# A change to a kernel

A Trainium2 kernel in Tile. Each change is traced through the code before it is run; then its result is given, and at the end why.

## The reference

~~~python
import jax, jax.numpy as jnp
from jax import lax
import numpy as np
D_MODEL = 1024
BATCH = 1
SEQ = 512
DEPTH = 1
GDN_HEADS = 8
GDN_DK = 128
GDN_DV = 128
GDN_CONV = 4
GDN_CHUNK = 64
FOX_HEADS = 8
FOX_DH = 128
FOX_BLOCK = 128
D_FF = 4 * D_MODEL
EPS = 1e-6
GDN_QK_W = GDN_HEADS * GDN_DK
GDN_V_W = GDN_HEADS * GDN_DV
FOX_W = FOX_HEADS * FOX_DH
IN_SPLITS = (GDN_QK_W, GDN_QK_W, GDN_V_W, GDN_V_W, GDN_HEADS, GDN_HEADS,
             FOX_W, FOX_W, FOX_W, FOX_HEADS, D_MODEL, D_MODEL)
N_IN = sum(IN_SPLITS)
kernel_name = "hybrid_gdn_fox_gated_merge_block"
def rmsnorm(x, g):
    xf = x.astype(jnp.float32)
    y = xf * lax.rsqrt(jnp.mean(xf * xf, axis=-1, keepdims=True) + EPS)
    return (y * g.astype(jnp.float32)).astype(x.dtype)
def l2norm(x):
    xf = x.astype(jnp.float32)
    return xf * lax.rsqrt(jnp.sum(xf * xf, axis=-1, keepdims=True) + EPS)
def to_heads(x, n_heads):
    b, t, w = x.shape
    return x.reshape(b, t, n_heads, w // n_heads).transpose(0, 2, 1, 3)
def causal_depthwise_conv(x, w):
    k_width = w.shape[0]
    t = x.shape[1]
    xp = jnp.pad(x, ((0, 0), (k_width - 1, 0), (0, 0)))
    y = xp[:, 0:t] * w[0]
    for i in range(1, k_width):
        y = y + xp[:, i:i + t] * w[i]
    return y
def gated_delta_rule_chunked(q, k, v, g, beta):
    b, h, t, dk = q.shape
    dv = v.shape[-1]
    c = GDN_CHUNK
    n = t // c
    q = q.reshape(b, h, n, c, dk)
    k = k.reshape(b, h, n, c, dk)
    v = v.reshape(b, h, n, c, dv)
    g = g.reshape(b, h, n, c)
    beta = beta.reshape(b, h, n, c)
    G = jnp.cumsum(g, axis=-1)
    diff = G[..., :, None] - G[..., None, :]
    tri_incl = jnp.tril(jnp.ones((c, c), dtype=bool))
    tri_strict = jnp.tril(jnp.ones((c, c), dtype=bool), -1)
    decay = jnp.where(tri_incl, jnp.exp(jnp.where(tri_incl, diff, 0.0)), 0.0)
    kk = jnp.einsum('bhncd,bhnsd->bhncs', k, k)
    a_mat = jnp.where(tri_strict, beta[..., None] * kk * decay, 0.0)
    eye = jnp.eye(c, dtype=jnp.float32)
    rhs = jnp.concatenate([v * beta[..., None], k * (beta * jnp.exp(G))[..., None]], axis=-1)
    a_full = jnp.broadcast_to(a_mat + eye, (b, h, n, c, c))
    sol = lax.linalg.triangular_solve(a_full, rhs, left_side=True, lower=True,
                                      unit_diagonal=True)
    value, k_cum = sol[..., :dv], sol[..., dv:]
    attn_intra = jnp.einsum('bhncd,bhnsd->bhncs', q, k) * decay
    q_dec = q * jnp.exp(G)[..., None]
    g_last = G[..., -1:]
    k_dec = k * jnp.exp(g_last - G)[..., None]
    chunk_decay = jnp.exp(g_last[..., 0])
    def step(s, inp):
        value_c, kcum_c, attn_c, qdec_c, kdec_c, dec_c = inp
        v_new = value_c - jnp.einsum('bhcd,bhde->bhce', kcum_c, s)
        o = (jnp.einsum('bhcd,bhde->bhce', qdec_c, s)
             + jnp.einsum('bhcs,bhse->bhce', attn_c, v_new))
        s = s * dec_c[..., None, None] + jnp.einsum('bhcd,bhce->bhde', kdec_c, v_new)
        return s, o
    xs = tuple(jnp.moveaxis(a, 2, 0) for a in (value, k_cum, attn_intra, q_dec, k_dec, chunk_decay))
    s0 = jnp.zeros((b, h, dk, dv), jnp.float32)
    _, o = lax.scan(step, s0, xs)
    return jnp.moveaxis(o, 0, 2).reshape(b, h, t, dv)
def forgetting_attention(q, k, v, log_f):
    t = q.shape[2]
    cum = jnp.cumsum(log_f, axis=-1)
    scale = FOX_DH ** -0.5
    outs = []
    for i in range(t // FOX_BLOCK):
        q0 = i * FOX_BLOCK
        q1 = q0 + FOX_BLOCK
        s = (jnp.einsum('bhqd,bhkd->bhqk', q[:, :, q0:q1], k[:, :, :q1]) * scale
             + cum[:, :, q0:q1, None] - cum[:, :, None, :q1])
        mask = (q0 + jnp.arange(FOX_BLOCK))[:, None] >= jnp.arange(q1)[None, :]
        p = jax.nn.softmax(jnp.where(mask, s, -jnp.inf), axis=-1)
        outs.append(jnp.einsum('bhqk,bhkd->bhqd', p, v[:, :, :q1]))
    return jnp.concatenate(outs, axis=2)
def setup_inputs(seed: int = 0) -> dict:
    key = jax.random.key(seed)
    ks = jax.random.split(key, 20)
    f32 = jnp.float32
    def nrm(k, shape, fan_in):
        return jax.random.normal(k, shape, f32) * (fan_in ** -0.5)
    def gain(k, shape):
        return 1.0 + 0.02 * jax.random.normal(k, shape, f32)
    dt = jnp.exp(jax.random.uniform(ks[5], (DEPTH, GDN_HEADS), f32,
                                    minval=float(np.log(1e-3)), maxval=float(np.log(1e-1))))
    return {
        "x": jax.random.normal(ks[0], (BATCH, SEQ, D_MODEL), f32),
        "norm_mix_g": gain(ks[1], (DEPTH, D_MODEL)),
        "w_in": nrm(ks[2], (DEPTH, D_MODEL, N_IN), D_MODEL),
        "gdn_conv_w": nrm(ks[3], (DEPTH, GDN_CONV, 2 * GDN_QK_W + GDN_V_W), GDN_CONV),
        "gdn_a_log": jnp.log(jax.random.uniform(ks[4], (DEPTH, GDN_HEADS), f32, minval=1.0, maxval=16.0)),
        "gdn_dt_bias": dt + jnp.log(-jnp.expm1(-dt)),
        "gdn_norm_g": gain(ks[6], (DEPTH, GDN_DV)),
        "fox_q_norm_g": gain(ks[7], (DEPTH, FOX_DH)),
        "fox_k_norm_g": gain(ks[8], (DEPTH, FOX_DH)),
        "fox_f_bias": jax.random.uniform(ks[9], (DEPTH, FOX_HEADS), f32, minval=2.0, maxval=6.0),
        "w_proj_gdn": nrm(ks[10], (DEPTH, GDN_V_W, D_MODEL), GDN_V_W),
        "w_proj_fox": nrm(ks[11], (DEPTH, FOX_W, D_MODEL), FOX_W),
        "w_out": nrm(ks[12], (DEPTH, D_MODEL, D_MODEL), D_MODEL),
        "norm_mlp_g": gain(ks[13], (DEPTH, D_MODEL)),
        "w_up": nrm(ks[14], (DEPTH, D_MODEL, D_FF), D_MODEL),
        "w_down": nrm(ks[15], (DEPTH, D_FF, D_MODEL), D_FF),
    }
def reference(x, norm_mix_g, w_in, gdn_conv_w, gdn_a_log, gdn_dt_bias, gdn_norm_g,
              fox_q_norm_g, fox_k_norm_g, fox_f_bias, w_proj_gdn, w_proj_fox, w_out,
              norm_mlp_g, w_up, w_down):
    f32 = jnp.float32
    b, t, _ = x.shape
    split_idx = [int(i) for i in np.cumsum(IN_SPLITS)[:-1]]
    for l in range(DEPTH):
        u = rmsnorm(x, norm_mix_g[l])
        proj = u @ w_in[l]
        (gq, gk, gv, gz, ga, gb, fq, fk, fv, ff, gate_a, gate_b) = jnp.split(proj, split_idx, axis=-1)
        qkv = jax.nn.silu(causal_depthwise_conv(jnp.concatenate([gq, gk, gv], axis=-1), gdn_conv_w[l]))
        cq, ck, cv = jnp.split(qkv, [GDN_QK_W, 2 * GDN_QK_W], axis=-1)
        qh = l2norm(to_heads(cq, GDN_HEADS)) * (GDN_DK ** -0.5)
        kh = l2norm(to_heads(ck, GDN_HEADS))
        vh = to_heads(cv, GDN_HEADS).astype(f32)
        beta = jax.nn.sigmoid(gb.astype(f32)).transpose(0, 2, 1)
        g = (-jnp.exp(gdn_a_log[l].astype(f32))
             * jax.nn.softplus(ga.astype(f32) + gdn_dt_bias[l].astype(f32))).transpose(0, 2, 1)
        o_a = gated_delta_rule_chunked(qh, kh, vh, g, beta).transpose(0, 2, 1, 3)
        z = gz.reshape(b, t, GDN_HEADS, GDN_DV).astype(f32)
        o_a = rmsnorm(o_a, gdn_norm_g[l]) * jax.nn.silu(z)
        y_a = o_a.reshape(b, t, GDN_V_W).astype(x.dtype) @ w_proj_gdn[l]
        fqh = rmsnorm(to_heads(fq, FOX_HEADS), fox_q_norm_g[l]).astype(f32)
        fkh = rmsnorm(to_heads(fk, FOX_HEADS), fox_k_norm_g[l]).astype(f32)
        fvh = to_heads(fv, FOX_HEADS).astype(f32)
        log_f = jax.nn.log_sigmoid(ff.astype(f32) + fox_f_bias[l].astype(f32)).transpose(0, 2, 1)
        o_b = forgetting_attention(fqh, fkh, fvh, log_f).transpose(0, 2, 1, 3)
        y_b = o_b.reshape(b, t, FOX_W).astype(x.dtype) @ w_proj_fox[l]
        merged = jax.nn.sigmoid(gate_a) * y_a + jax.nn.sigmoid(gate_b) * y_b
        h = x + merged @ w_out[l]
        hn = rmsnorm(h, norm_mlp_g[l])
        x = h + jnp.square(jax.nn.relu(hn @ w_up[l])) @ w_down[l]
    return x
_drawn_inputs = setup_inputs
def setup_inputs(seed=0):
    import zlib
    import numpy as np
    out = dict(_drawn_inputs(seed))
    spreads = {}
    factors = {'norm_mix_g': 4.378,
     'gdn_norm_g': 8.0,
     'fox_q_norm_g': 8.0,
     'fox_k_norm_g': 8.0,
     'norm_mlp_g': 12.158}
    for name, (base, spread) in spreads.items():
        noise = np.random.default_rng([zlib.crc32(name.encode()), seed]).standard_normal(out[name].shape)
        drawn = base * np.exp(spread * noise) if base else spread * noise
        out[name] = __import__('jax').numpy.asarray(drawn.astype(out[name].dtype))
    for name, factor in factors.items():
        out[name] = (out[name] * factor).astype(out[name].dtype)
    return out
~~~

## The kernel

This version passes the check below. Parts that the changes do not touch are left out, as marked.

~~~python
from contextlib import ExitStack
import concourse.bass as bass
import concourse.tile as tile
from concourse import mybir
from concourse.masks import (make_identity, make_lower_triangular, make_upper_triangular)
F32 = mybir.dt.float32
F32R = mybir.dt.float32r
AF = mybir.ActivationFunctionType
ALU = mybir.AluOpType
AX = mybir.AxisListType
PSUM = bass.MemoryType.PSUM
DRAM = bass.MemoryType.DRAM
P = 128
T = 512
D = 1024
KT = D // P
H = 8
NCH = T // P
EPS = 1e-6
NPG = 53
NACC = 12
NB21 = 2
LA_MLP = 3
LA_RAW_MLP = 5
PER_UNIT = 2
PIN = (400, 400, 0)
NMM = 3
NZX = 6
DC = 2
IN_AT = 6
LATE = 2
NFW = 2
NWARM = 10
NZ1 = 6
LA_NEW = 7
LA_RAW = 3
LA_SPLIT = 2
INV_STEP = (2500, 900)
def hybrid_block(tc, a, out):
    nc = tc.nc
    ctx = ExitStack()
    cp = ctx.enter_context(tc.tile_pool(name="cp", bufs=1))
    pgp = ctx.enter_context(tc.tile_pool(name="pgp", bufs=NPG))
    wraw = ctx.enter_context(tc.tile_pool(name="wraw", bufs=3))
    whl = ctx.enter_context(tc.tile_pool(name="whl", bufs=4))
    smp = ctx.enter_context(tc.tile_pool(name="smp", bufs=8))
    drp = ctx.enter_context(tc.tile_pool(name="drp", bufs=1, space=DRAM))
    mix = ExitStack()
    cm = mix.enter_context(tc.tile_pool(name="cm", bufs=1))
    rwp = mix.enter_context(tc.tile_pool(name="rwp", bufs=3))
    atp = mix.enter_context(tc.tile_pool(name="atp", bufs=1))
    sbp = mix.enter_context(tc.tile_pool(name="sbp", bufs=1))
    fxp = mix.enter_context(tc.tile_pool(name="fxp", bufs=2))
    swp = mix.enter_context(tc.tile_pool(name="swp", bufs=2))
    pmm = ctx.enter_context(tc.tile_pool(name="pmm", bufs=NMM, space=PSUM))
    psx = ExitStack()
    pat = psx.enter_context(tc.tile_pool(name="pat", bufs=8 - NMM, space=PSUM))
    n_names = [0]
    def nm(s):
        n_names[0] += 1
        return f"{s}_{n_names[0]}"
    TAGS = {"junk": 2, "proj": 4}
    TAGS_OF = {"relu": "proj", "z": "proj", "sg": "proj", "sq": "junk"}
    FOX_TAGS = ("bias", "p", "pTs")
    def page(dt=F32, s="pg"):
        if s in FOX_TAGS:
            return fxp.tile([P, T], dt, tag=s, name=nm(s))
        tag = TAGS_OF.get(s, s)
        if tag in TAGS:
            return pgp.tile([P, T], dt, tag=tag, name=nm(s), bufs=TAGS[tag])
        return pgp.tile([P, T], dt, tag="pg", name=nm(s))
    KEEP = ("ones", "ident", "c_norm_mlp_g", "ss_h", "r2_h")
    def const(shape, s, dt=F32):
        return (cp if s in KEEP else cm).tile(shape, dt, tag=s, name=s)
    def small(n, s="sm"):
        return smp.tile([P, n], F32, tag="sm", name=nm(s))
    mmfree = [f"mm{i}" for i in range(NMM)]
    def mmps(s="mm", keep=False):
        tag = mmfree.pop(0)
        t = pmm.tile([P, T], F32, tag=tag, name=nm(s), bufs=1)
        if keep:
            return t, tag
        mmfree.append(tag)
        return t
    def atps(s="at"):
        return pat.tile([P, T], F32, tag="at", name=nm(s))
    def v3(ap, n):
        return ap.rearrange("p (a b) -> p a b", a=n)
    def bc(ap, n):
        return ap.unsqueeze(2).to_broadcast(list(ap.shape) + [n])
    def cs(c):
        return slice(c * P, (c + 1) * P)
    mm = nc.tensor.matmul
    vec, act, pool = nc.vector, nc.scalar, nc.gpsimd
    def transposes(src, s):
        pt = atps(s)
        for c in range(NCH):
            nc.tensor.transpose(pt[:, cs(c)], src[:, cs(c)], ident)
        return pt
    tasks = []
    def tick():
        for t in list(tasks):
            try:
                next(t)
            except StopIteration:
                tasks.remove(t)
    def finish(*which):
        while any(t in tasks for t in which):
            tick()
    def start(gen):
        tasks.append(gen)
        return gen
    stores = []
    def store_late(dst, src):
        for _ in range(LATE):
            yield
        nc.sync.dma_start(dst, src)
    seq = [("w_ab", 0)] + [("w_z", i) for i in range(NZ1)]
    seq += [("w_gdn", i) for i in range(12)] + [("w_fox", i) for i in range(12)]
    seq += [("w_z", i) for i in range(NZ1, H)] + [("w_gdn", 12 + i) for i in range(12)]
    NST = 7
    STREAM = [("P1", 0), ("P2", 0), ("P5", 0), ("P1", 1), ("P3", 0), ("P6", 0), ("P2", 1), ("P7", 0), ("P5", 1),
              ("P4", 0), ("P3", 1), ("P6", 1)]
    STREAM += [e for c in range(2, NST)
               for e in (("P1", c), ("P2", c), ("P7", c - 1), ("P5", c), ("P4", c - 1), ("P3", c), ("P6", c))]
    STREAM += [(None, 0), ("P7", NST - 1), (None, 1), ("P4", NST - 1)]
    seq += [(p, ("w_st", c, 0)) if p else ("w_pg", c) for p, c in STREAM]
    seq += [("w_pg", i) for i in range(2, KT)] + [("w_pf", i) for i in range(KT)]
    NC, NSUB = 4, 2
    ORDER = ("P1", "P2", "P5", "P3", "P6", "P7", "P4")
    MLP = [("w_o", 0, p, s_) for p, s_ in (("P1", 0), ("P2", 0), ("P1", 1), ("P2", 1))]
    MLP += [(w, 0, p, s_) for w, ps in (("w_o", ORDER[2:]), ("w_u", ORDER[:2])) for p in ps for s_ in range(NSUB)]
    for c in range(NC):
        more = c + 1 < NC
        MLP += [(w, c_, p, s_) for w, c_, p in (
            ("w_u", c, "P5"), ("w_d", c - 1 if more else -1, "P4"), ("w_u", c, "P3"), ("w_u", c, "P6"), ("w_u", c, "P7"),
# ... lines 137 to 140 left out
    FACTOR = {"P1": (0, None), "P2": (3, None), "P5": (1, "P1"), "P6": (2, "P5"), "P3": (2, None), "P7": (1, "P3"),
              "P4": (3, "P6")}
    seq += [(p, (w, c, s_)) for w, c, p, s_ in MLP]
    raws, units = {}, []
    pos = [0]
    factors = {}
    LONE = [("P7", ("w_d", NC - 1, s_)) for s_ in range(NSUB)]
    begun = {}
    fresh = []
    def begin(n):
        nme, (w, c, s_) = seq[n]
        begun[n] = fresh[s_].tile([P, D], F32, tag="raw", name=nm("draw"))
        nc.sync.dma_start(begun[n], a[w][c, 1, s_])
    def load(n):
        nme, i = seq[n]
        if nme in FACTOR:
            w, c, s_ = i
            q, old = FACTOR[nme]
            if old is None:
                if w == "w_st":
                    raw = (swp if nme == "P1" else wraw).tile([P, D], F32, tag="raw", name=nm("sraw"))
                else:
                    raw = fresh[2 if nme == "P2" else s_].tile([P, D], F32, tag="raw", name=nm("draw"))
                nc.sync.dma_start(raw, a[w][c, q, s_])
            elif (nme, i) in LONE:
                if n not in begun:
                    begin(n)
                raw = begun[n]
                nc.gpsimd.dma_start(raw, a[w][c, 2, s_], accum_op=ALU.add)
            else:
                raw = factors[old, i]
                assert seq.index((old, i)) < len(units)
                nc.gpsimd.dma_start(raw, a[w][c, q, s_], accum_op=ALU.add)
            factors[nme, i] = raw
# ... lines 175 to 177 left out
        raw = wraw.tile([P, D], F32, tag="raw", name=nm("raw"))
# ... lines 179 to 182 left out
    def prefetch_raw(n):
        for m in range(pos[0], min(len(seq), n)):
            if m not in raws:
                load(m)
    def prefetch_new(n):
        for m in range(pos[0], min(len(seq), n)):
            if fresh and m not in raws and seq[m][0] in FACTOR and FACTOR[seq[m][0]][1] is None and seq[m][1][0] != "w_st":
                load(m)
            if seq[m] in LONE and m not in begun:
                begin(m)
    def prefetch_split(n):
        while len(units) < min(len(seq), n):
            raw, cuts = raws[len(units)]
            hi = whl.tile([P, D], F32R, tag="hi", name=nm("hi"))
            if not units:
                h3 = v3(hi[:, 0:512], KT)
                r3 = v3(raw[:, 0:256], KT)
                act.copy(h3[:, :, 0:32], r3)
                vec.tensor_tensor(h3[:, :, 32:64], r3, h3[:, :, 0:32].bitcast(F32), op=ALU.subtract)
                units.append((hi, None))
                continue
            lo = whl.tile([P, D], F32R, tag="lo", name=nm("lo"))
            for c in cuts:
                act.copy(hi[:, c], raw[:, c])
                vec.tensor_tensor(lo[:, c], raw[:, c], hi[:, c].bitcast(F32), op=ALU.subtract)
            units.append((hi, lo))
    def unit(nme):
        n = pos[0]
        assert seq[n][0] == nme, (seq[n], nme)
        pos[0] += 1
        prefetch_split(n + 1 + LA_SPLIT)
        prefetch_raw(n + 1 + LA_RAW)
        prefetch_new(n + 1 + LA_NEW)
        return units[n]
    def dense(nme, rhi, rlo, cols=P):
        hi, lo = unit(nme)
        ps = mmps()
        o = ps[:cols, :]
        for k in range(KT):
            w = hi[:, k * cols:(k + 1) * cols]
            mm(o, w, rhi(k), start=(k == 0), stop=False)
            mm(o, w, rlo(k), start=False, stop=False)
        tick()
        for k in range(KT):
            mm(o, lo[:, k * cols:(k + 1) * cols], rhi(k), start=False, stop=(k == KT - 1))
        return ps
    def split(src, scale=None, dst=None):
        hi, lo = dst or (page(F32R, "hi")[:, :], page(F32R, "lo")[:, :])
        if scale is None:
            act.copy(hi, src)
            vec.tensor_tensor(lo, src, hi.bitcast(F32), op=ALU.subtract)
        else:
            act.activation(hi, src, AF.Copy, scale=scale)
            vec.scalar_tensor_tensor(lo, src, scale, hi.bitcast(F32),
                                     op0=ALU.mult, op1=ALU.subtract)
        return hi, lo
# ... lines 239 to 249 left out
    def small_in(name, shape, eng=None):
        t = const(shape, "c_" + name)
        (eng or nc.sync).dma_start(t, a[name])
        return t
    def small_row(name, n):
        t = const([P, n], "c_" + name)
        nc.sync.dma_start(t, a[name].partition_broadcast(P))
        return t
# ... lines 258 to 283 left out
    def rsq(dst, src):
        pool.tensor_tensor(dst, src, expo[:, 0:src.shape[-1]], op=ALU.pow)
    def sumsq(sqs):
        pss = atps("ss")
        for c in range(NCH):
            mm(pss[:, c * 64:(c + 1) * 64], sqs[:, cs(c)], ones[:, 0:64], start=True, stop=True)
        return pss
    def inv_rms(pss, rs, rb):
        for c in range(NCH):
            vec.tensor_scalar(rs[:, c:c + 1], pss[:, c * 64:c * 64 + 1], 1.0 / D, EPS, op0=ALU.mult, op1=ALU.add)
        rsq(rs, rs)
        yield
        prb = atps("rb")
        for c in range(NCH):
            mm(prb[:, cs(c)], rs[:, c:c + 1].to_broadcast([P, P]), ident, start=True, stop=True)
        act.copy(rb, prb)
    uhi, ulo = [page(F32R, "uhi") for _ in range(KT)], [page(F32R, "ulo") for _ in range(KT)]
    rs = const([P, NCH], "rs")
    rb = const([P, T], "rb")
    def xh(k):
        return xs[k][0]
    def xl(k):
        return xs[k][1]
    def uh(k):
        return uhi[k][:, :]
    def ul(k):
        return ulo[k][:, :]
    xs = []
    early = [(atp, "AT", 4), (sbp, "sub", 2)]
    spots = []
    for pool_, tag, n in early:
        t = pool_.tile([P, n * T], F32R, tag=tag, name=nm("xs"))
# ... lines 316 to 336 left out
    def normalise():
        for k in range(KT):
            pool.tensor_tensor(xt[k], xt[k], rb, op=ALU.mult)
            split(xt[k], mix_g[:, k:k + 1], dst=(uh(k), ul(k)))
            nc.sync.dma_start(ud[k], xt[k])
            if k % 2:
                yield
    ud = drp.tile([KT, P, T], F32, tag="ud", name="ud")
# ... lines 345 to 350 left out
        for part in range(2):
# ... lines 352 to 383 left out
    rowd = drp.tile([3, NCH, H, P], F32, tag="rowd", name="rowd")
    def rowc(t):
        return t[:, :].unsqueeze(1).to_broadcast([P, NCH, H])
# ... lines 387 to 408 left out
        vec.tensor_scalar(beta, beta, 1.0, None, op0=ALU.add)
        vec.reciprocal(beta, beta)
        zz = const([P, NCH, 16], "zz")
        vec.tensor_scalar(zz, ee, 2.0, None, op0=ALU.add)
        vec.reciprocal(zz, zz)
        vec.tensor_tensor(zz, zz, ee, op=ALU.mult)
        vec.tensor_tensor(ee, zz, zz, op=ALU.mult)
# ... lines 416 to 419 left out
        vec.scalar_tensor_tensor(pp, pp, 1.0, zz, op0=ALU.add, op1=ALU.mult)
        vec.tensor_scalar(yy, yy, 0.0, None, op0=ALU.max)
        vec.scalar_tensor_tensor(gf, pp, 2.0, yy, op0=ALU.mult, op1=ALU.add)
# ... lines 423 to 454 left out
    def row_tile(src, v=None):
        t = rwp.tile([P, T], F32, tag="row", name=nm("row"))
        nc.sync.dma_start(v3(t[:, :], NCH) if v else t, src)
        return t
    def row_page(kind, h):
        return row_tile(rowd[kind, :, h, :].partition_broadcast(P), True)
    G = 4
    NI = G * NCH
    B = 32
    ssqa = const([P, NCH, H], "ssqa")
    oad = drp.tile([H, P, T], F32, tag="oad", name="oad")
    zd = drp.tile([H, P, T], F32, tag="zd", name="zd")
    inverted = [False, False]
    obd = drp.tile([H, P, T], F32, tag="obd", name="obd")
    def uppers(shape=(P, NCH, P)):
        return upper[:, :].unsqueeze(1).to_broadcast(list(shape))
    def decays(g, box, after=None):
        while after is not None and after in tasks:
            yield
        hs = range(g * G, g * G + G)
        brs = {}
        for p in range(0, G, DC):
            pds = {}
            for h in hs[p:p + DC]:
                pds[h] = atps("D")
                for j, gg in enumerate((ghi[:, :, :].bitcast(F32), glo)):
                    gu = page(F32R, "gu")
                    pool.tensor_tensor(v3(gu[:, :], NCH), uppers(), bc(gg[:, :, h], P), op=ALU.mult)
                    mm(pds[h], slow, gu, start=(j == 0), stop=(j == 1))
                yield
            for h in hs[p:p + DC]:
                em = page(s="em")
                act.activation(em, pds[h], AF.Exp)
                box[h] = [em]
            yield
            for h in hs[p:p + DC]:
                em = box[h][0]
                pool.tensor_tensor(v3(em[:, :], NCH), v3(em[:, :], NCH), uppers(), op=ALU.mult)
                yield
        for h in hs:
            br = row_page(1, h)
            eb = page(s="eb")
            pool.tensor_tensor(eb, box[h][0], br, op=ALU.mult)
            box[h].append(eb)
            yield
    def project(h, j):
        ps = dense("w_gdn", uh, ul)
        cw = convw[:, h * 3 + j, :]
        y = page(s="conv")
        act.activation(y, ps, AF.Copy, scale=cw[:, 3:4])
        for i in (2, 1, 0):
            s = 3 - i
            vec.scalar_tensor_tensor(y[:, s:], ps[:, :T - s], cw[:, i:i + 1], y[:, s:],
                                     op0=ALU.mult, op1=ALU.add)
        act.activation(y, y, AF.Silu)
        return y
    def squares(src, sums):
        junk = page(s="junk")
        for c in range(NCH):
            act.activation(junk[:, cs(c)], src[:, cs(c)], AF.Square, accum_out=sums[:, c:c + 1])
    def head(h, AT, q, k, v, box, res):
        pk = transposes(k, "ktm")
# ... lines 517 to 519 left out
        vec.tensor_scalar(ss, ss, EPS, None, op0=ALU.add)
        rsq(r, ss)
        vec.tensor_tensor(r2, r, r, op=ALU.mult)
        vec.tensor_tensor(kd, r2, kds[:, :, h], op=ALU.mult)
        vec.tensor_tensor(bv, ss, r, op=ALU.mult)
# ... lines 525 to 534 left out
        yield
        while len(box.get(h, ())) < 2:
            yield
        em, eb = box[h]
# ... lines 539 to 555 left out
        for kind, t in enumerate((k, q, kn, vb, am)):
            start(store_late(res[kind, :, :, hi_, :].rearrange("c p e -> p c e"), v3(t[:, :], NCH)))
    HB = B // 2
    x_id = const([P, B * HB], "x_id")
    def invert(AT, rest, ahead):
# ... lines 561 to 565 left out
        E_ = sbp.tile([P, B * B], F32, tag="sub", name=nm("E"))
        vec.transpose(E_[:, :].rearrange("p (c d i) -> p c d i", c=B, d=2),
                      dg[:, :].rearrange("p (i c) -> p c i", i=NI).unsqueeze(2).to_broadcast([P, B, 2, NI]))
        X_ = page(s="X")
# ... lines 570 to 574 left out
        for j in range(B - 1):
            r, n = B - 1 - j, j // 2 + 1
            tmp = smp.tile([P, 144], F32, tag="tmp", name=nm("tmp"), bufs=2)
# ... lines 578 to 588 left out
        XT = page(s="XT")
# ... lines 590 to 592 left out
        X2 = sbp.tile([P, NI, 64], F32, tag="sub", name=nm("X2"))
# ... lines 594 to 634 left out
                    mm(pt[0:64, s], last[64:128, s], AT[64:128, j0 - 8 + i, 64:128], start=True, stop=True)
                if more:
                    mm(pq[64:128, s], AT[0:64, j0 + i, 64:128], X2[0:64, j0 + i, :], start=True, stop=True)
            if last is not None:
                act.mul(AT[0:64, j0 - 8:j0, 64:128], v3(pt[0:64, :], 8), -1.0)
            if more:
                q6 = page(s="Q6s")
                vec.tensor_copy(q6[64:128, :], pq[64:128, :])
            yield
    vec.transpose(x_id[:, :].rearrange("p (r c) -> p c r", c=HB),
                  blk_id[:, :].unsqueeze(2).to_broadcast([P, B, NI]))
    def fetch(g, hd, kind, c):
        t = page(s="hd")
        nc.sync.dma_start(v3(t[:, :], G), hd[kind, c])
        return [t[:, cs(i)] for i in range(G)]
    outs = []
    def gdn_out(g, c, om, junk):
        hs, s = slice(g * G, (g + 1) * G), cs(c)
        yield
        so = small(12, "sso")
        vec.tensor_reduce(so[:, 0:4], v3(junk[:, :], G), axis=AX.X, op=ALU.add)
        vec.tensor_scalar(so[:, 4:8], ssqa[:, c, hs], EPS, EPS * P * P, op0=ALU.add, op1=ALU.mult)
        vec.tensor_tensor(so[:, 0:4], so[:, 0:4], so[:, 4:8], op=ALU.add)
        vec.tensor_scalar(so[:, 0:4], so[:, 0:4], 1.0 / P, None, op0=ALU.mult)
        rsq(so[:, 8:12], so[:, 0:4])
        pool.tensor_tensor(v3(om[:, :], G), v3(om[:, :], G), bc(so[:, 8:12], P), op=ALU.mult)
        z = page(s="zc")
        nc.sync.dma_start(v3(z[:, :], G), zd[hs, :, s].rearrange("h p e -> p h e"))
        yield
        yield
        pt = transposes(om, "omT")
        vec.scalar_tensor_tensor(z, pt, gdn_g, z, op0=ALU.mult, op1=ALU.mult)
        for _ in range(LATE):
            yield
        nc.sync.dma_start(oad[hs, :, s].rearrange("h p e -> p h e"), v3(z[:, :], G))
    def scan(g, AT, hd, got):
        st = None
        vs, kns, ams = got
        for c in range(NCH):
            s = cs(c)
            if c > 0:
                pw = atps("w")
                for i in range(G):
                    mm(pw[:, cs(i)], ks[i], st[:, cs(i)], start=True, stop=True)
                for i in range(G):
                    r = vs[i]
# ... lines 681 to 691 left out
            if c < NCH - 1:
                pS = atps("S")
                for i in range(G):
                    mm(pS[:, cs(i)], kns[i], vn[:, cs(i)], start=True, stop=True)
                sn = page(s="st")
                if c == 0:
                    vec.tensor_copy(sn, pS)
                else:
                    for i in range(G):
                        vec.scalar_tensor_tensor(sn[:, cs(i)], st[:, cs(i)], dec[:, c, g * G + i:g * G + i + 1],
                                                 pS[:, cs(i)], op0=ALU.mult, op1=ALU.add)
            po = atps("o")
            for i in range(G):
                if c > 0:
                    mm(po[:, cs(i)], qs[i], st[:, cs(i)], start=True, stop=False)
                mm(po[:, cs(i)], ams[i], vn[:, cs(i)], start=(c == 0), stop=True)
            om = page(s="om")
# ... lines 709 to 711 left out
            if c < NCH - 1:
                st = sn
                if c + 1 < NCH - 1:
                    kns = fetch(g, hd, 2, c + 1)
                qs, ams = fetch(g, hd, 1, c + 1), fetch(g, hd, 4, c + 1)
            outs.append(start(gdn_out(g, c, om, junk)))
            yield
    def group_chain(g, AT, hd, heads):
        while any(t in tasks for t in heads):
            yield
        got = []
        yield from invert(AT, INV_STEP[g], lambda: got.extend(fetch(g, hd, kind, 0) for kind in (3, 2, 4)))
        inverted[g] = True
        yield from scan(g, AT, hd, got)
    def gdn_group(g, box):
        AT = atp.tile([P, NI, P], F32, tag="AT", name=nm("AT"))
        hd = drp.tile([5, NCH, P, G, P], F32, tag=f"hd{g}", name=f"hd{g}")
        hts = []
        for i in range(G):
            h = g * G + i
            ys = []
            for j in range(3):
                ys.append(project(h, j))
                tick()
            hts.append(start(head(h, AT, *ys, box, hd)))
        return start(group_chain(g, AT, hd, hts))
    fq = []
    hold = [False]
    taken = [0]
    at = [0]
    rows_of = {}
    def bias_rows(n):
        if n < len(fq) and n not in rows_of:
            rows_of[n] = row_page(2, fq[n][0])
        return rows_of.get(n)
    def fox_worker(after=None):
        while after is not None and not inverted[after]:
            yield
        while taken[0] < H:
            if taken[0] >= len(fq) or hold[0]:
                yield
                continue
# ... lines 754 to 828 left out
    def fox_pair(hp):
        vts = ([], [])
        for pn in range(3):
            us = [unit("w_fox"), unit("w_fox")]
            pg2 = [page(s="fqk"), page(s="fqk")]
            for t2 in range(2):
                ps = mmps("fx")
                for tb in (2 * t2, 2 * t2 + 1):
                    o = ps[:, (tb % 2) * 256:(tb % 2 + 1) * 256]
                    for k in range(KT):
                        w = us[k // 4][0][:, (k % 4) * 256:(k % 4 + 1) * 256]
                        mm(o, uhi[k][:, cs(tb)], w, start=(k == 0), stop=False)
                        mm(o, ulo[k][:, cs(tb)], w, start=False, stop=False)
                    for k in range(KT):
                        mm(o, uhi[k][:, cs(tb)], us[k // 4][1][:, (k % 4) * 256:(k % 4 + 1) * 256], start=False,
                           stop=(k == KT - 1))
                    if tb % 2 == 0:
                        tick()
                if pn < 2:
                    act.copy(pg2[t2], ps)
                else:
                    for j in range(2):
                        (vec.tensor_copy if j else act.copy)(
                            v3(pg2[j][:, 2 * t2 * P:(2 * t2 + 2) * P], 2), v3(ps[:, :], 2)[:, :, cs(j)])
                tick()
            if pn < 2:
                fq.append((2 * hp + pn, pg2, vts[pn]))
            else:
                for v, x in zip(vts, pg2):
                    v += [x[:, cs(c)] for c in range(NCH)]
    def stream(parts, other):
        bank = {}
        def to(c, i, l, b, op=None):
            for f, x in enumerate(parts[c][1](i, l)):
                n = x.shape[-1]
                ps = bank[c, b][0][:, f * n:(f + 1) * n]
                if op is None:
                    act.copy(x, ps)
                else:
                    vec.tensor_tensor(x, x, ps, op=op)
        for p, c in STREAM:
            if p is None:
                other()
                continue
            hi, lo = unit(p)
            b = {"P2": "W", "P5": "V", "P3": "V"}.get(p, "U")
            first = (c, b) not in bank
            if first:
                bank[c, b] = mmps("st", keep=True)
            for t in range(2):
                o = bank[c, b][0][:, t * 256:(t + 1) * 256]
                for x, j in ((hi, 0), (hi, 1), (lo, 0)):
                    for k in range(4):
                        u = uforms[p, k][j]
                        u, w = ((u[:, cs(t)], x[:, k * 256:(k + 1) * 256]) if parts[c][0] else
                                (x[:, (2 * k + t) * P:(2 * k + t + 1) * P], u))
                        mm(o, u, w, start=first and t == 0 and k == 0 and j == 0 and x is hi, stop=x is lo and k == 3,
                           skip_group_check=True)
            done = parts[c][2]
            at[0] = c
            if p == "P1":
                to(c, 0, 0, "U")
            elif p == "P2":
                to(c, 0, 0, "W", ALU.add)
            elif p == "P5":
                to(c, 1, 1, "V")
            elif p == "P3":
                to(c, 0, 1, "V")
            elif p == "P6":
                to(c, 0, 1, "U", ALU.subtract)
            elif p == "P7":
                to(c, 1, 1, "U", ALU.subtract)
                done(1)
            else:
                to(c, 1, 0, "U")
                done(0)
            if p in ("P2", "P3", "P4"):
                mmfree.append(bank[c, b][1])
            tick()
    def fox_chunk(l0, l1):
        ps = {}
        def pages(i, l):
            if (i, l) not in ps:
                ps[i, l] = page(s="fqk")
            return [ps[i, l]]
        def done(l):
            h, v = (l0, l1)[l]
            x = [ps[i, l] for i in range(2)]
            if h is None:
                for j in range(2):
                    v[j].extend(x[tb // 2][:, tb % 2 * 256 + j * P:tb % 2 * 256 + (j + 1) * P] for tb in range(NCH))
            else:
                fq.append((h, x, v))
        return True, pages, done
    def gate_chunk(part, to):
        def pages(i, l):
            while len(to) < 4 * part + 4:
                to.append(page(s="gate"))
            return [x[:, i * 256:(i + 1) * 256] for x in to[4 * part + 2 * l:4 * part + 2 * l + 2]]
        def done(l):
            pass
        return False, pages, done
    gt = start(gates(fps[0]))
    tick()
    tick()
    def zgate(h):
        if h < 2:
            ps = fps[1 + h]
        elif h < NZX:
            ps = dense("w_z", xh, xl)
        else:
            ps = dense("w_z", uh, ul)
        z = page(s="proj")
        if h < NZX:
            vec.tensor_tensor(z, ps, rb, op=ALU.mult)
            ps = z
        act.activation(z, ps, AF.Silu)
        nc.sync.dma_start(zd[h], z)
        tick()
    for h in range(NZ1):
        zgate(h)
    box = {}
    start(decays(0, box, gt))
    fws = [start(fox_worker())]
    ch0 = gdn_group(0, box)
    fox_pair(0)
    fu = start(factors_u())
    fox_pair(1)
    start(decays(1, box, ch0))
    hold[0] = True
    for h in range(NZ1, H):
        zgate(h)
    ch1 = gdn_group(1, box)
    hold[0] = False
    finish(fu)
    fws += [start(fox_worker()) for _ in range(1, NFW)]
    def lst(ts_, j):
        return lambda k: ts_[k][j]
    oa = []
    def outputs_in():
        while at[0] < IN_AT or ch1 in tasks or any(t in tasks for t in (*outs, *fws, *stores)):
            yield
        for n in range(KT):
            act.activation(sga[n], sga[n], AF.Sigmoid)
            oa.append(split(row_tile(oad[n])))
            if n % 2:
                yield
    def outputs_in2():
        for n in range(KT):
            act.activation(mg[n], mg[n], AF.Sigmoid)
            obs.append(split(row_tile(obd[n])))
            yield
    ot = start(outputs_in())
    obs = []
    sga, ma, mg = [], [], []
    def merge_gdn():
        if ot in tasks:
            finish(*fws, ot)
        ps = dense("w_pg", lst(oa, 0), lst(oa, 1))
        n = len(ma)
        vec.tensor_tensor(sga[n], ps, sga[n], op=ALU.mult)
        ma.append(sga[n])
        tick()
    v45, v67 = ([], []), ([], [])
    parts = [fox_chunk((None, v45), (4, v45[0])), fox_chunk((6, v67[0]), (5, v45[1])), fox_chunk((7, v67[1]), (None, v67))]
    parts += [gate_chunk(i, to) for to in (sga, mg) for i in range(2)]
    stream(parts, merge_gdn)
    ot2 = start(outputs_in2())
    while len(ma) < KT:
        merge_gdn()
    finish(ot2)
    mix.close()
    fresh[:] = [wraw, ctx.enter_context(tc.tile_pool(name="draw", bufs=3)),
                ctx.enter_context(tc.tile_pool(name="draw2", bufs=NB21))]
    accp = ctx.enter_context(tc.tile_pool(name="accp", bufs=NACC))
    def accpage(s):
        return accp.tile([P, T], F32, tag="acc", name=nm(s))
    def quarters(s):
        return [{(i, j): page(s=s) for j in range(2) for i in range(2)} for _ in range(NSUB)]
    def of_half(pg_, f):
        return pg_[:, f * 256:(f + 1) * 256]
    class Pinned:
        def __init__(self, eng, pinned):
            self.eng, self.pinned = eng, pinned
        def __getattr__(self, op):
            f = getattr(self.eng, op)
            return (lambda *args, **kw: tc.keep_in_program_order(f(*args, **kw))) if self.pinned[0] else f
    pins = [False], [False], [False]
    pvec, pact, ppe = [Pinned(eng, pin) for eng, pin in zip((vec, act, nc.tensor), pins)]
    later = []
    SUMS = (("P5", "a"), ("P5", "b"), ("P6", "a"), ("P3", "a"), ("P3", "b"), ("P6", "b"), ("P7", "a"), ("P7", "b"),
            ("P4", "a"), ("P4", "b"))
    def form_task(q, res, p, s_, steps):
        if "a" in steps:
            x = {"P1": (0, 0), "P2": (0, 1), "P4": (1, 1)}.get(p)
            if x is not None:
                x = q[x]
            elif p == "P7":
                x = q[1, 0]
                pvec.tensor_tensor(x, q[0, 0], x, op=ALU.subtract)
            else:
                x = accpage("s")
                if p == "P5":
                    pvec.tensor_tensor(x, q[1, 0], q[1, 1], op=ALU.subtract)
                elif p == "P6":
                    pvec.tensor_tensor(x, res["P5", s_, "x"], q[0, 0], op=ALU.subtract)
                else:
# ... lines 1036 to 1039 left out
        if "b" in steps:
# ... lines 1041 to 1043 left out
            res[p, s_] = hi, lo
    def forms_later(qs, res, steps, parts=range(NSUB), front=False):
        new = [(form_task, qs[s_], res, p, s_, st) for p, st in steps for s_ in parts]
        later[:] = new + later if front else later + new
    def cost(task):
        f, *args = task
        if f is count:
            return 0
        return 0 if f is form_task and args[2] in ("P1", "P2", "P4") and args[4] == "a" else 1
    def next_task():
        f, *args = later.pop(0)
        f(*args)
    merged = quarters("m")
    mforms = {}
    for n in range(KT):
        s_, j, f = n // 4, n // 2 % 2, n % 2
        ps = dense("w_pf", lst(obs, 0), lst(obs, 1))
        sg = mg[n]
        vec.tensor_tensor(sg, ps, sg, op=ALU.mult)
# ... lines 1063 to 1071 left out
    pq = ctx.enter_context(tc.tile_pool(name="pq", bufs=8 - NMM, space=PSUM))
    free = [(pq, f"pq{i}") for i in range(8 - NMM)] + [(pmm, tag) for tag in mmfree]
    def bank_new(s):
        pool_, tag = free.pop(0)
        return pool_.tile([P, T], F32, tag=tag, name=nm(s), bufs=1), (pool_, tag)
    def banks_back(key):
        free.extend(back for _, back in banks_of.pop(key))
    LAST = {"U": "P4", "V": "P3", "W": "P2", "X": "P4"}
    BANKS = {"P1": ("U", True), "P2": ("W", True), "P5": ("V", True), "P6": ("U", False), "P3": ("V", False),
             "P7": ("U", False), "P4": ("U", False)}
    accs = [[accpage("acc") for _ in range(2)] for _ in range(NCH)]
    for tb in range(NCH):
# ... lines 1084 to 1086 left out
    def apart(w, c):
        return w == "w_o" or (w, c) == ("w_d", NC - 1)
    def banks(w, c, p, s_):
        b, first = ("X", True) if apart(w, c) and p == "P4" else BANKS[p]
        if first and s_ == 0:
            banks_of[w, c, b] = [bank_new("mlp"), bank_new("mlp")]
        gone = s_ == NSUB - 1 and p == ("P7" if b == "U" and apart(w, c) else LAST[b])
        return [t for t, _ in banks_of[w, c, b]], first, [(banks_back, (w, c, b))] if gone else []
    def tokens_product(c, p, s_, form, ps, first):
        whi, wlo = units[pos[0] - 1]
        shi, slo = form
        for t in range(2):
            for f in range(2):
                wh, wl = whi[:, f * T:(f + 1) * T], wlo[:, f * T:(f + 1) * T]
                k = slice(f * 256 + t * P, f * 256 + (t + 1) * P)
                last = s_ == NSUB - 1 and f == 1
                ppe.matmul(ps[t], shi[:, k], wh, start=first and s_ == 0 and f == 0, stop=False, skip_group_check=True)
                ppe.matmul(ps[t], slo[:, k], wh, start=False, stop=False, skip_group_check=True)
                ppe.matmul(ps[t], shi[:, k], wl, start=False, stop=last, skip_group_check=True)
    def add_task(acc, ps, op, by=None):
        if by is None:
            pvec.tensor_tensor(acc, acc, ps, op=op)
        else:
            pvec.scalar_tensor_tensor(acc, ps, by, acc, op0=ALU.mult, op1=ALU.add)
    def count(w, c, i, l, done):
        n = left[w, c, i, l] = left.get((w, c, i, l), 0) + 1
        if n == (1 if not apart(w, c) and (i, l) == (1, 0) else 2):
            done(i, l)
    def add_product(w, c, p, ps, done):
        add, sub = ALU.add, ALU.subtract
        for i, l, op in {"P1": [(0, 0, add)], "P2": [(0, 0, add)], "P5": [(1, 1, add)], "P3": [(0, 1, add)],
                         "P6": [(0, 1, sub)], "P7": [(1, 1, sub)] + ([(1, 0, add)] if apart(w, c) else []),
                         "P4": [(1, 0, add)]}[p]:
            for t in range(2):
                tb = 2 * i + t
                by = () if w == "w_o" else (r2_h[:, 1 if op == sub else 0, tb:tb + 1],)
                yield (add_task, accs[tb][l], ps[t], op) + by
            yield count, w, c, i, l, done
# ... lines 1125 to 1128 left out
    before = []
    ready = [2, 2]
    def h_done(i, l):
        before.append((turn_h, i, l))
    def squares_h(i, l):
        for t in range(2):
            junk = page(s="junk")
            pact.activation(junk, accs[2 * i + t][l], AF.Square, accum_out=ss_h[:, 2 * i + t, l:l + 1])
    def factor_h():
        r, m = r2_h[:, 0, :], r2_h[:, 1, :]
        pvec.tensor_tensor(r, ss_h[:, :, 0], ss_h[:, :, 1], op=ALU.add)
        pvec.tensor_scalar(r, r, 1.0 / D, EPS, op0=ALU.mult, op1=ALU.add)
        pvec.reciprocal(r, r)
        pvec.tensor_scalar(m, r, -1.0, None, op0=ALU.mult)
# ... lines 1143 to 1175 left out
    def blocks_product(c, p, s_, forms, ps, first):
        whi, wlo = units[pos[0] - 1]
        for j in range(2):
            for f in range(2):
                o = of_half(ps[s_], f)
                for part, wx in ((0, whi), (1, whi), (0, wlo)):
                    for kb in (2 * j, 2 * j + 1):
                        ppe.matmul(o, wx[:, (2 * kb + f) * P:(2 * kb + f + 1) * P], of_half(forms[j][part], kb % 2),
                                   start=first and f == 0 and part == 0 and wx is whi and kb == 0,
                                   stop=wx is wlo and kb == 3, skip_group_check=True)
    def give(i, l):
        for tb in (2 * i, 2 * i + 1):
            nc.sync.dma_start(out[tb][:, l * T:(l + 1) * T], accs[tb][l])
    MADE = {"P2": (("P1", "a"), ("P1", "b")), "P6": (("P2", "a"), ("P2", "b")), "P4": SUMS}
    evicted = []
    for k, (w, c, p, s_) in enumerate(MLP):
# ... lines 1192 to 1198 left out
        pos[0] += 1
        new = range(len(units), min(len(seq), n + 1 + LA_MLP))
        for m in new:
            hi, lo = whl.tile([P, D], F32R, tag="hi", name=nm("hi")), whl.tile([P, D], F32R, tag="lo", name=nm("lo"))
            pact.copy(hi, raws[m][0])
            units.append((hi, lo))
        for f, *args in evicted:
            f(*args)
            used += f is add_task or (f is evict and args[0] in ("P2", "P6", "P7"))
        for m in new:
            hi, lo = units[m]
            pvec.tensor_tensor(lo, raws[m][0], hi[:, :].bitcast(F32), op=ALU.subtract)
        prefetch_raw(n + 1 + LA_RAW_MLP)
        prefetch_new(n + 1 + LA_NEW)
        res = {"w_o": mforms, "w_u": hforms}.get(w) or mlp[c][1]
        needs = [(p, s_)] if w != "w_u" else [(p, j) for j in range(NSUB)]
        while any(k not in res for k in needs) or later and used + cost(later[0]) <= (3 if w == "w_o" else 3 if w == "w_u" and c == 0 else PER_UNIT):
            used += cost(later[0])
            next_task()
        ps, first, gone = banks(w, c, p, s_)
        if w == "w_u":
            if p == "P1" and s_ == 0:
                mlp[c] = quarters("act"), {}
            qs, forms = mlp[c]
            blocks_product(c, p, s_, [hforms[k] for k in needs], ps, first)
            evicted = [(evict, p, qs[s_], ps[s_])]
            if s_ == NSUB - 1 and p in MADE:
                steps = MADE[p]
                if p == "P4" and c == NC - 1:
                    steps = sorted(steps, key=lambda st: ("P5", "P6", "P3", "P7", "P4").index(st[0]))
                evicted.append((forms_later, qs, forms, steps))
        else:
            tokens_product(c, p, s_, res[p, s_], ps, first)
# ... lines 1232 to 1234 left out
    for f, *args in evicted:
        f(*args)
    assert not tasks and pos[0] == len(seq)
    ctx.close()
def _layout(inputs):
    import numpy as np
    f = {k: np.asarray(v) for k, v in inputs.items()}
    c = np.ascontiguousarray
    def units(w):
        n = w.shape[1] // P
        return c(w.reshape(KT, P, n, P).transpose(2, 1, 0, 3).reshape(n, P, D))
    w = f["w_in"][0]
    o = {}
    x = f["x"][0]
    o["xT"] = c(x.T.reshape(KT, P, T))
    ab = np.zeros((D, 32), w.dtype)
    ab[:, 0:16] = w[:, 4096:4112]
    ab[:, 16:24] = w[:, 7184:7192]
    o["w_ab"] = c(ab.reshape(KT, P, 32).transpose(1, 0, 2).reshape(1, P, KT * 32))
    qkv = w[:, 0:3072].reshape(D, 3, H, P).transpose(0, 2, 1, 3).reshape(D, 3072)
    o["w_gdn"] = units(qkv)
    o["conv"] = c(f["gdn_conv_w"][0].reshape(4, 3, H, P).transpose(3, 2, 1, 0).reshape(P, 24, 4))
    fx = w[:, 4112:7184].reshape(D, 3, H, P)
    pan = []
    for hp in range(2):
        for h in (2 * hp, 2 * hp + 1):
            pan.append(np.concatenate([fx[:, 0, h], fx[:, 1, h]], axis=1))
        pan.append(np.concatenate([fx[:, 2, 2 * hp], fx[:, 2, 2 * hp + 1]], axis=1))
    o["w_fox"] = c(np.stack(pan).reshape(6, 2, 4, P, 256).transpose(0, 1, 3, 2, 4).reshape(12, P, D))
    q, k, v = [[fx[:, j, h] for h in range(H)] for j in range(3)]
    st = [np.concatenate(b, axis=1) for b in
          ((v[4], v[5], q[4], k[4]), (q[6], k[6], q[5], k[5]), (q[7], k[7], v[6], v[7]))]
    st += [w[:, n + T * i:n + T * i + T] for n in (7192, 8216) for i in range(2)]
    st = np.stack(st).reshape(7, 2, 4, P, 2, 256)
    o["w_st"] = c(np.stack([st[:, j, :, :, l] for j, l in ((0, 0), (0, 1), (1, 1), (1, 0))], 1)
                  .transpose(0, 1, 3, 2, 4).reshape(7, 4, 1, P, D))
    o["w_z"] = units(w[:, 3072:4096])
    o["w_pg"] = units(f["w_proj_gdn"][0])
    o["w_pf"] = units(f["w_proj_fox"][0])
    quarters = ((0, 0), (0, 1), (1, 1), (1, 0))
    def tokens_quarters(w):
        n = w.shape[0] // D
        wq = w.reshape(n, 2, 2, 2, P, 2, T)
        return c(np.stack([wq[:, :, j, :, :, l] for j, l in quarters], 1).transpose(0, 1, 2, 4, 3, 5)
                 .reshape(n, 4, 2, P, D))
    o["w_o"] = tokens_quarters(f["w_out"][0])
    o["w_d"] = tokens_quarters(f["w_down"][0])
    wq = f["w_up"][0].reshape(2, 2, 2, P, 4, 2, 2, 2, P)
    o["w_u"] = c(np.stack([wq[:, j, :, :, :, :, l] for j, l in quarters], 0)
                 .transpose(4, 0, 5, 3, 1, 2, 6, 7).reshape(4, 4, 2, P, D))
    o["x"] = c(x.reshape(NCH, P, D))
    o["norm_mix_g"] = c(f["norm_mix_g"][0].reshape(KT, P).T)
    o["norm_mlp_g"] = c(f["norm_mlp_g"][0].reshape(KT, P).T)
    o["gdn_a_log"] = c(f["gdn_a_log"][0])
    o["gdn_dt_bias"] = c(f["gdn_dt_bias"][0])
    o["fox_f_bias"] = c(f["fox_f_bias"][0])
    for n in ("gdn_norm_g", "fox_q_norm_g", "fox_k_norm_g"):
        o[n] = c(f[n][0].reshape(P, 1))
    return o
def kernel(**inputs):
    import numpy as np
    import concourse.bacc as _bacc
    from concourse.bass_utils import run_bass_kernel_spmd as _run
    arrays = _layout(inputs)
    nc = _bacc.Bacc("TRN2", target_bir_lowering=False, num_devices=1, dynamic_dma_scratch_size=8192)
    aps = {n: nc.dram_tensor(n, v.shape, mybir.dt.from_np(v.dtype), kind="ExternalInput").ap()
           for n, v in arrays.items()}
    out = nc.dram_tensor("out", (NCH, P, D), F32, kind="ExternalOutput").ap()
    with tile.TileContext(nc, schedule_with_timeline_sim=True) as tc:
        hybrid_block(tc, aps, out)
    r = _run(nc, [arrays], core_ids=[0])
    return np.asarray(r.results[0]["out"]).reshape(1, T, D)
~~~

## The check

Each version is built for the chip and then run in the instruction-level simulator with its race detector on. The run must end, and the outputs must be finite and agree with the reference within bounds. A version can fail by a data race, a semaphore race, a deadlock, NaN or inf, wrong values, a read of memory that it has not written, or a refusal by the build. The simulator fills memory that was never written with NaN and refuses most reads of bytes that still belong to an earlier tile. Tile gives a tile its slot at its first write; tiles of one tag take their slots in the order in which the code first writes them, while other ready work may be reordered; a deadlock over slots is found when the kernel is built.

## Change 1, to the kernel above

~~~diff
--- before.py
+++ after.py
@@ -25,13 +25,14 @@
 PER_UNIT = 2
 PIN = (400, 400, 0)
 NMM = 3
-NZX = 6
+NZX = 4
 DC = 2
-IN_AT = 6
+IN_AT = 7
 LATE = 2
 NFW = 2
 NWARM = 10
-NZ1 = 6
+NZ1 = 4
+NGX = 2
 LA_NEW = 7
 LA_RAW = 3
 LA_SPLIT = 2
@@ -117,8 +118,8 @@
         nc.sync.dma_start(dst, src)
     seq = [("w_ab", 0)] + [("w_z", i) for i in range(NZ1)]
     seq += [("w_gdn", i) for i in range(12)] + [("w_fox", i) for i in range(12)]
-    seq += [("w_z", i) for i in range(NZ1, H)] + [("w_gdn", 12 + i) for i in range(12)]
-    NST = 7
+    seq += [("w_gdn", 12 + i) for i in range(12)]
+    NST = 8
     STREAM = [("P1", 0), ("P2", 0), ("P5", 0), ("P1", 1), ("P3", 0), ("P6", 0), ("P2", 1), ("P7", 0), ("P5", 1),
               ("P4", 0), ("P3", 1), ("P6", 1)]
     STREAM += [e for c in range(2, NST)
@@ -498,7 +499,13 @@
             box[h].append(eb)
             yield
     def project(h, j):
-        ps = dense("w_gdn", uh, ul)
+        if 3 * h + j < NGX:
+            ps = dense("w_gdn", xh, xl)
+            pr = page(s="proj")
+            vec.tensor_tensor(pr, ps, rb, op=ALU.mult)
+            ps = pr
+        else:
+            ps = dense("w_gdn", uh, ul)
         cw = convw[:, h * 3 + j, :]
         y = page(s="conv")
         act.activation(y, ps, AF.Copy, scale=cw[:, 3:4])
@@ -647,7 +654,7 @@
         t = page(s="hd")
         nc.sync.dma_start(v3(t[:, :], G), hd[kind, c])
         return [t[:, cs(i)] for i in range(G)]
-    outs = []
+    outs, zst = [], []
     def gdn_out(g, c, om, junk):
         hs, s = slice(g * G, (g + 1) * G), cs(c)
         yield
@@ -658,6 +665,8 @@
         vec.tensor_scalar(so[:, 0:4], so[:, 0:4], 1.0 / P, None, op0=ALU.mult)
         rsq(so[:, 8:12], so[:, 0:4])
         pool.tensor_tensor(v3(om[:, :], G), v3(om[:, :], G), bc(so[:, 8:12], P), op=ALU.mult)
+        while g and (len(zst) < G or any(t in tasks for t in zst)):
+            yield
         z = page(s="zc")
         nc.sync.dma_start(v3(z[:, :], G), zd[hs, :, s].rearrange("h p e -> p h e"))
         yield
@@ -920,13 +929,16 @@
             else:
                 fq.append((h, x, v))
         return True, pages, done
-    def gate_chunk(part, to):
+    def gate_chunk(part, to, silu=False):
         def pages(i, l):
             while len(to) < 4 * part + 4:
                 to.append(page(s="gate"))
             return [x[:, i * 256:(i + 1) * 256] for x in to[4 * part + 2 * l:4 * part + 2 * l + 2]]
         def done(l):
-            pass
+            for f in range(2 if silu else 0):
+                z = to[2 * l + f]
+                act.activation(z, z, AF.Silu)
+                zst.append(start(store_late(zd[G + 2 * l + f], z)))
         return False, pages, done
     gt = start(gates(fps[0]))
     tick()
@@ -934,15 +946,11 @@
     def zgate(h):
         if h < 2:
             ps = fps[1 + h]
-        elif h < NZX:
+        else:
             ps = dense("w_z", xh, xl)
-        else:
-            ps = dense("w_z", uh, ul)
         z = page(s="proj")
-        if h < NZX:
-            vec.tensor_tensor(z, ps, rb, op=ALU.mult)
-            ps = z
-        act.activation(z, ps, AF.Silu)
+        vec.tensor_tensor(z, ps, rb, op=ALU.mult)
+        act.activation(z, z, AF.Silu)
         nc.sync.dma_start(zd[h], z)
         tick()
     for h in range(NZ1):
@@ -956,8 +964,6 @@
     fox_pair(1)
     start(decays(1, box, ch0))
     hold[0] = True
-    for h in range(NZ1, H):
-        zgate(h)
     ch1 = gdn_group(1, box)
     hold[0] = False
     finish(fu)
@@ -991,6 +997,7 @@
         tick()
     v45, v67 = ([], []), ([], [])
     parts = [fox_chunk((None, v45), (4, v45[0])), fox_chunk((6, v67[0]), (5, v45[1])), fox_chunk((7, v67[1]), (None, v67))]
+    parts.append(gate_chunk(0, [], True))
     parts += [gate_chunk(i, to) for to in (sga, mg) for i in range(2)]
     stream(parts, merge_gdn)
     ot2 = start(outputs_in2())
@@ -1264,11 +1271,12 @@
     q, k, v = [[fx[:, j, h] for h in range(H)] for j in range(3)]
     st = [np.concatenate(b, axis=1) for b in
           ((v[4], v[5], q[4], k[4]), (q[6], k[6], q[5], k[5]), (q[7], k[7], v[6], v[7]))]
+    st.append(w[:, 3584:4096])
     st += [w[:, n + T * i:n + T * i + T] for n in (7192, 8216) for i in range(2)]
-    st = np.stack(st).reshape(7, 2, 4, P, 2, 256)
+    st = np.stack(st).reshape(8, 2, 4, P, 2, 256)
     o["w_st"] = c(np.stack([st[:, j, :, :, l] for j, l in ((0, 0), (0, 1), (1, 1), (1, 0))], 1)
-                  .transpose(0, 1, 3, 2, 4).reshape(7, 4, 1, P, D))
-    o["w_z"] = units(w[:, 3072:4096])
+                  .transpose(0, 1, 3, 2, 4).reshape(8, 4, 1, P, D))
+    o["w_z"] = units(w[:, 3072:3584])
     o["w_pg"] = units(f["w_proj_gdn"][0])
     o["w_pf"] = units(f["w_proj_fox"][0])
     quarters = ((0, 0), (0, 1), (1, 1), (1, 0))
~~~

### Trace

1. Hunks in order.
- Constants: `NZX` 4 (no longer read), `IN_AT` 7, `NZ1` 4, new `NGX = 2`.
- `seq` loses `w_z` 4..7; `NST = 8` lengthens `STREAM` by one chunk of seven units.
- `project`: for `3*h+j < 2` it uses `xh`, `xl`, a "proj" page, and `rb`.
- New list `zst`; `gdn_out` of group 1 yields until four stores are traced.
- `gate_chunk` gains `silu`: Silu in place on "gate" pages (tag "pg"), then a store to `zd[4..7]`.
- `zgate` always uses `xh`/`xl` and `rb`; the second `zgate` loop goes.
- `parts` gains chunk 3 for z.
- `_layout`: `w_st` has 8 chunks, with `w[:, 3584:4096]` at index 3; `w_z` has 4 units.

2. Unit order. `seq`: `w_ab`, `w_z` 0..3, 12 `w_gdn`, 12 `w_fox`, 12 `w_gdn`, `STREAM`. Consumption: `zgate` 0,1 use `fps`; 2,3 call `dense("w_z")`; then `gdn_group(0)`, two `fox_pair`, `gdn_group(1)`. Names match the `assert` in `unit`. `STREAM` has 12 + 6×7 + 4 = 58 entries over c = 0..7, and `parts` has 3 + 1 + 4 = 8. `w_z` has 512/128 = 4 units, indexed 0..3. These counts agree.

3. Columns. gz spans 3072..4096, head h at 3072 + 128h, so heads 4..7 are 3584..4096. Chunk 3 has the same (1024, 512) shape as the others. `pages(i, l)` returns `to[2l:2l+2]`, sliced by token half i; page `2l+f` holds features 256l + 128f on partitions and tokens on the free axis. This is head `G + 2l + f`, the layout that `zgate` writes into `zd[h]`. `uforms` is presumably built from the normalised u, as the sigmoid gates of chunks 4..7 need; `factors_u` is left out. No `rb` is then due. Index and layout close.

4. Are the pages complete at `done(l)`? For l = 1: (1,1) gets P5 copy then P7 subtract; (0,1) gets P3 copy then P6 subtract. `("P6", 3)` precedes `("P7", 3)`, which sits in the c = 4 round and calls `done(1)`. For l = 0: (0,0) gets P1 and P2, (1,0) gets P4, which calls `done(0)`. Every quarter is final before Silu. After `done`, no `to(3, ...)` touches those pages: P4 writes only l = 0. `act.activation(z, z, AF.Silu)` is SBUF to SBUF on ScalarE, a legal form; the tile dependencies place it after the VectorE subtracts and before the store.

5. Is `zd[4..7]` written before it is read? `gdn_out` for g = 1 spins until `len(zst) == 4` and all four `store_late` tasks have left `tasks`, which occurs only after their `dma_start` is traced. The read `zd[hs, :, s]` with hs = 4..8 is thus traced after the writes to the same DRAM tile. The Trainium skill, "DMA: Bandwidth & Descriptors", says a shared queue does not order a read after a write; the order comes from the dependency on tile `zd`. Group 0 reads `zd[0..3]`, written by `zgate` 0..3. Closed by the `while g and ...` line.

6. Does tracing end? `outputs_in` needs `at[0] >= 7` and none of `ch1`, `outs`, `fws` and `stores` left in `tasks`. `at[0]` becomes 7 at `("P1", 7)` but takes 6 at `("P7", 6)` and `("P4", 6)`, ending at 7 after `("P6", 7)`. `(None, 0)` calls `finish(*fws, ot)` only if `ot` is still in `tasks`, and then with `at[0] = 7`. `zst` is full after `("P4", 3)` plus two ticks, far earlier. `sga` (chunks 4, 5) is final at `("P4", 5)` in round 6; `mg` (chunks 6, 7) after the stream. No Python loop hangs.

7. `project` with xs. `xs` views live in `early = [(atp, "AT", 4), (sbp, "sub", 2)]`, both pools with bufs = 1; lines 316 to 336 are left out. The "AT" tile is n·T = 2048 columns, the size of `AT` [P, 16, 128]. In `gdn_group(0)` `AT` is named before the projections, but takes its slot at its first write, inside `head`. `head(0)` starts only after `project(0, 0..2)`; the xs reads are in (0,0) and (0,1), traced earlier. The early tile's release waits on those matmuls, which need only weights and an mm bank. `invert`'s "sub" tile comes later still. No cycle here.

8. Were xs pages reused? The number of dense calls reading xs was 4 (`zgate` 2..5); now it is 2 + 2 = 4, at the same unit positions in `seq` (3..6). Ticks: old `dense` and `zgate` gave two per unit; `dense` plus the `tick()` in `gdn_group` give two. The lifetime of xs ends at the same trace point, with `decays(0)` started two units earlier, gated by `gt`. Any xs parts on "pg" pages are released by their last reader like other tiles.

9. Values in `project`. `ps` is features × tokens, `rb` is [P, T] holding the per-token inverse rms on all partitions, the same product `zgate` used. xs must carry `mix_g` for `zgate` to have been right; that `split` is left out. `vec.tensor_tensor(pr, ps, rb)` has one PSUM input, within the one-input limit in the Trainium skill, "PSUM — Partial Sum Buffer". The conv then reads `pr` and `y`, two SBUF inputs both starting at partition 0, with `cw` also at partition 0, so the same-quadrant rule is met. `rb` is written before `zgate(0)`'s use, earlier in trace. "proj" has 4 slots; on the printed lines its tiles are four z pages, then two `pr`; each z is released by its store, which depends on nothing later.

10. Are uh/ul traced before `project(0, 2)`? It falls at unit index 7, where the old `project(0, 0)` fell, with the same tick count before it. Writes by `normalise` precede it as before.

11. Slot pressure on "pg" (53 slots). Group 1 now starts two units earlier relative to group 0, and `gdn_out(1, c)` may hold `om` while spinning. Group 1's chain needs heads, 31 steps of `invert` and the scan; `("P4", 3)` is about entry 31 of the stream, so the spin is short or absent. Four extra gate pages live until their stores, two from `("P1", 3)` and two from `("P5", 3)`; `sga`/`mg` allocation moves one round later, after fox pages have had more time to free. The peak cannot be summed from the printed lines. `AT` for group 1: `head(4)` writes it only after group 0's scan releases the single slot; previously two `zgate` units lay before group 1 and now none, so `head(4)` could be traced before the last reads of group 0's `AT`. The line `while len(box.get(h, ())) < 2: yield` closes this: `decays(1, box, ch0)` fills `box[4]` only after `ch0` has left `tasks`. Whether the `AT` write lies after that line is in the left-out lines 539 to 555. Heads waiting longer hold more conv pages, which leaves a slot deadlock possible but not shown.

12. Removed block: `zgate` 6, 7 under `hold`; their ticks go, but no task waits on their count, and their `zd` writes are replaced in step 5.

13. Weighing. No fault is certain on the printed lines. The riskiest new access is the read of `zd[4..7]`, closed by `while g and (len(zst) < G or any(t in tasks for t in zst))`. The remaining risk is a "pg" slot deadlock at build. The forecast is a pass.

Verdict before the run: it passes the check (chance of passing: 72 in 100).

### Result

The version passed the check. It also gave the right result on a Trainium2 chip.

## Why change 1 passed

A near version produced NaN or inf:

~~~text
NonfiniteError: zd_359 has 65536 nan elements, 100%
~~~

From that version to this one:

~~~diff
--- before.py
+++ after.py
@@ -655,5 +655,5 @@
         nc.sync.dma_start(v3(t[:, :], G), hd[kind, c])
         return [t[:, cs(i)] for i in range(G)]
-    outs = []
+    outs, zst = [], []
     def gdn_out(g, c, om, junk):
         hs, s = slice(g * G, (g + 1) * G), cs(c)
@@ -666,4 +666,6 @@
         rsq(so[:, 8:12], so[:, 0:4])
         pool.tensor_tensor(v3(om[:, :], G), v3(om[:, :], G), bc(so[:, 8:12], P), op=ALU.mult)
+        while g and (len(zst) < G or any(t in tasks for t in zst)):
+            yield
         z = page(s="zc")
         nc.sync.dma_start(v3(z[:, :], G), zd[hs, :, s].rearrange("h p e -> p h e"))
@@ -937,5 +939,5 @@
                 z = to[2 * l + f]
                 act.activation(z, z, AF.Silu)
-                start(store_late(zd[G + 2 * l + f], z))
+                zst.append(start(store_late(zd[G + 2 * l + f], z)))
         return False, pages, done
     gt = start(gates(fps[0]))
~~~

The change moves the z gates of heads 4..7 out of the two `zgate` loops into stream chunk 3, so `zd[4..7]` is now written late, by `store_late` tasks started in `done(l)`, while `gdn_out` of group 1 reads `zd[hs, :, s]` with `hs` = 4..8 whenever the scan gets there. Tile records a read-after-write dependency only on a write traced before the read, so trace order decides. The line `while g and (len(zst) < G or any(t in tasks for t in zst)):` holds the read until all four stores have been started and have left `tasks`, which happens only after their `dma_start` is traced.

The near version lacked that wait and the list `zst`. Its message reports `zd_359` with 65536 NaN elements, 100%: 4 heads × 128 × 128, one chunk's read, the one in `gdn_out` of group 1 (the only read that the added wait holds back), traced before any of the four stores and so meeting never-written DRAM. In the starting kernel the same read was safe because `zgate` had stored all eight heads before `gdn_group(1, box)`. The rule comes from the code and the message; the Trainium skill, "DMA: Bandwidth & Descriptors", adds that a shared queue does not order a read after a write. The near version on a chip: not run.

The trace in hindsight. The forecast was right; step 5 decided it, naming the wait line that the near version lacked.

Step 11 understated the wait in "the spin is short or absent": the near run's fully NaN read shows group 1 reaches `zd` before the stores, so the spin is not absent; how long it lasts is not shown.

Steps 3, 7, 9, 10 and 11 rested on left-out lines (`factors_u`, the xs split, `head`). The result settles them: `uforms` needs no `rb`, xs carries `mix_g`, and no "pg" or "AT" slot deadlock arose.

To carry over. When a change moves the write of a DRAM scratch tile from an early loop into a later, deferred task, find every task that reads those indices and check that a line holds the read until the storing `dma_start` has been traced, not merely until its task has been started.
